# A change to a kernel

A Trainium2 kernel in Tile. Each change is traced through the code before it is run; then its result is given, and at the end why.

## The inputs

From the reference program:

~~~python
D_MODEL = 2048
BATCH = 1
SEQ = 512
DEPTH = 1
DEC_BATCH = 8
DEC_SEQ = 4
PAST_LEN = 2048
PAGE_SIZE = 128
HEAD_DIM = 64
D_CONV = D_MODEL // 2
N_HEADS = (D_MODEL // 2) // HEAD_DIM
D_ATTN = N_HEADS * HEAD_DIM
D_MIX = D_CONV + D_ATTN
CONV_A_WIDTH = 31
DIL_PATTERNS = ((128, 1), (512, 4), (2048, 16))
WIN_MAX = max(w for w, _ in DIL_PATTERNS)
ROPE_THETA = 10000.0
D_FF = 5632
FFN_CONV_WIDTH = 3
EPS = 1e-6
NEG_INF = -1e30
kernel_name = 'hymba_conformer_dilated_convffn_step'
_drawn_inputs = setup_inputs
def setup_inputs(seed: int = 0) -> dict:
    key = jax.random.key(seed)
    ks = jax.random.split(key, 26)
    def nrm(k, shape, s):
        return jax.random.normal(k, shape, jnp.float32) * s
    wb = min(WIN_MAX, PAST_LEN)
    L = DEPTH
    return {
        'x_prompt': nrm(ks[0], (BATCH, SEQ, D_MODEL), 1.0),
        'x_sample': nrm(ks[1], (DEC_BATCH, DEC_SEQ, D_MODEL), 1.0),
        'cache_win_k': nrm(ks[2], (L, DEC_BATCH, wb, N_HEADS, HEAD_DIM), 1.0),
        'cache_win_v': nrm(ks[3], (L, DEC_BATCH, wb, N_HEADS, HEAD_DIM), 1.0),
        'state_conv_a': nrm(ks[4], (L, DEC_BATCH, CONV_A_WIDTH - 1, D_CONV), 0.5),
        'state_ffn_conv': nrm(ks[5], (L, DEC_BATCH, FFN_CONV_WIDTH - 1, 2 * D_FF), 0.5),
        'c_prompt': nrm(ks[6], (BATCH, D_MODEL), 1.0),
        'c_sample': nrm(ks[7], (DEC_BATCH, D_MODEL), 1.0),
        'norm_mix_g': 1.0 + nrm(ks[8], (L, D_MODEL), 0.02),
        'norm_ffn_g': 1.0 + nrm(ks[9], (L, D_MODEL), 0.02),
        'w_ada': nrm(ks[10], (L, D_MODEL, 6 * D_MODEL), 0.5 * D_MODEL ** -0.5),
        'b_ada': nrm(ks[11], (L, 6 * D_MODEL), 0.02),
        'w_in': nrm(ks[12], (L, D_MODEL, 2 * D_CONV + 3 * D_ATTN), D_MODEL ** -0.5),
        'conv_a_w': nrm(ks[13], (L, CONV_A_WIDTH, D_CONV), CONV_A_WIDTH ** -0.5),
        'conv_a_b': nrm(ks[14], (L, D_CONV), 0.02),
        'ln_a_g': 1.0 + nrm(ks[15], (L, D_CONV), 0.02),
        'ln_a_b': nrm(ks[16], (L, D_CONV), 0.02),
        'q_norm_g': 1.0 + nrm(ks[17], (L, HEAD_DIM), 0.02),
        'k_norm_g': 1.0 + nrm(ks[18], (L, HEAD_DIM), 0.02),
        'w_out': nrm(ks[19], (L, D_MIX, D_MODEL), D_MIX ** -0.5),
        'w_up': nrm(ks[20], (L, D_MODEL, 2 * D_FF), D_MODEL ** -0.5),
        'ffn_conv_w': nrm(ks[21], (L, FFN_CONV_WIDTH, 2 * D_FF), FFN_CONV_WIDTH ** -0.5),
        'ffn_conv_b': nrm(ks[22], (L, 2 * D_FF), 0.02),
        'w_down': nrm(ks[23], (L, D_FF, D_MODEL), D_FF ** -0.5),
    }
def setup_inputs(seed=0):
    import zlib
    import numpy as np
    out = dict(_drawn_inputs(seed))
    spreads = {}
    factors = {'norm_mix_g': 2.77,
     'norm_ffn_g': 2.921,
     'conv_a_b': 8.0,
     'ln_a_g': 8.0,
     'ln_a_b': 8.0,
     'q_norm_g': 8.0,
     'k_norm_g': 2.839,
     'ffn_conv_b': 8.0}
    for name, (base, spread) in spreads.items():
        noise = np.random.default_rng([zlib.crc32(name.encode()), seed]).standard_normal(out[name].shape)
        drawn = base * np.exp(spread * noise) if base else spread * noise
        out[name] = __import__('jax').numpy.asarray(drawn.astype(out[name].dtype))
    for name, factor in factors.items():
        out[name] = (out[name] * factor).astype(out[name].dtype)
    return out
~~~

## The kernel

This version passes the check below. Parts that the changes do not touch are left out, as marked.

~~~python
from collections import deque
from contextlib import ExitStack
from functools import partial
from itertools import chain
import numpy as np
import concourse.bass as bass
import concourse.tile as tile
from concourse import mybir
F32 = mybir.dt.float32
F32R = mybir.dt.float32r
AF = mybir.ActivationFunctionType
ALU = mybir.AluOpType
AX = mybir.AxisListType
PSUM = bass.MemoryType.PSUM
P = 128
D = 2048
KT = D // P
SEQ = 512
DB = 8
DT = 4
HALF = 272
HP = 256
HS = 16
N_HEADS = 16
HD = 64
NP = N_HEADS // 2
DC = 1024
CT = DC // P
W_CONV = 31
D_FF = 5632
FT = D_FF // P
UT = 2 * FT
PAST = 2048
EPS = 1e-6
NEG = -1e30
PATTERNS = ((128, 1), (512, 4), (2048, 16))
NOLD = 896
NKEY = NOLD + DB * DT
USEG = 2 + SEQ
UW = USEG + DB * (2 + DT)
UN = UW - 2
CHUNK = 4
NCHUNK = FT // CHUNK
RAW_W = 3
RAW_S = 4
W_BUFS = 5
T_BUFS = 4
QKR = 4
XB = 1
RATE = 2.4
FRATE = 4
TAPS = 3
SIDE2 = 4
PLAN = "h1 a2 h2 a3 h3 a4 h4 a5 h5 a6 a7 h6 m s q7 n v7"
RAW_G = 4
Q = 8
YM = 3
PLAIN = 3
NFIRST = 8
FIRST = ((0, 1), (1, 1), (2, 2), (4, 2), (6, 2), (8, 2), (10, 2), (12, 2), (14, 2))
ADA_STAGES = ([(k, 16 + k, n) for k, n in FIRST] + [(32, 36, 4), (40, 44, 4)] +
              [(48 + k, 64 + k, 4) for k in (0, 4, 8, 12)] + [(80, 84, 4), (88, 92, 4)])
VISITS = ([(f % CHUNK, f + 1 - min(f + 1, CHUNK), min(f + 1, CHUNK), 0 if f == CHUNK else None)
# ... lines 64 to 67 left out
OFF_IDENT, OFF_ONES, OFF_BLK = 0, 128, 256
OFF_HMASK = 384
C_SMALL = 392
C_ROPE = 2 * 2 * HALF
C_PM = 4 * P
C_SM = NKEY
def sample_positions():
    pos = np.arange(PAST)
    keep = (pos >= PAST - 512) | (pos % 16 < DT)
    return pos[keep]
def log_mult(delta):
    m = np.zeros(delta.shape, np.int64)
    for window, dil in PATTERNS:
        m += (delta >= 0) & (delta <= window) & (delta % dil == 0)
    return np.where(m > 0, 8.0 * np.log(np.maximum(m, 1)), NEG).astype(np.float32)
def token_positions():
    s = np.tile(PAST + np.arange(DT), DB // 2)
    return np.concatenate([np.arange(256), s, np.arange(256, 512), s])
def constants():
# ... lines 87 to 96 left out
    rope = np.concatenate([np.tile(cos, (4, 1)), np.tile(np.concatenate([-sin, sin]), (2, 1))], axis=1)
# ... lines 98 to 106 left out
def build(ctx, tc, A):
    nc = tc.nc
    def pool(name, bufs=1, space=None, side=None, to=ctx):
        kw = {"name": name, "bufs": bufs}
        if space is not None:
            kw["space"] = space
        if side is not None:
            kw["side"] = side
        return to.enter_context(tc.tile_pool(**kw))
# ... lines 116 to 123 left out
    def f32(p, shape, name, **kw):
        return p.tile(shape, F32, name=name, **kw)
    def main_ps():
        return ps_main.tile([P, 2, 512], F32, name="acc")
    def halves(t):
        return t[:, :, 0:HALF]
    def pv(t):
        return t[:, :, 0:HP]
    def sv(t):
        return t[:, :, HP:HALF]
    def sv4(t):
        return t[:, :, HP:HALF].rearrange("p c (b t) -> p c b t", t=DT)
    def strided(view, dims):
        return bass.AP(view.tensor, view.offset, [list(view.ap[0])] + dims)
    def per_batch(ap):
        return ap.rearrange("p (c b o) -> p c b o", c=2, o=1).broadcast_to([P, 2, DB // 2, DT])
# ... lines 140 to 162 left out
    def raw_tile():
        return rs.tile([P, 1024], F32, name="raw_s", bufs=RAW_S)
    def load_w(src):
        raw = wp.tile([P, 1024], F32, name="raw_w", bufs=RAW_W)
        ins = nc.sync.dma_start(raw, src).ins
        return raw.rearrange("p (u a m) -> p u a m", u=2, m=P), ins
    def split_w(r3):
        hi = wp.tile([P, 4, P], F32R, name="whi", bufs=3)
        lo = wp.tile([P, 4, P], F32R, name="wlo", bufs=3)
        pace[0] = split(hi, lo, r3)
        return hi, lo
    def at(x, k):
        return [t[:, k] for t in x]
    def mm3(out, whi, wlo, xhi, xlo, start, stop):
        prods = ((whi, xhi), (whi, xlo), (wlo, xhi))
        for i, (w, x) in enumerate(prods):
            for c in range(2):
                nc.tensor.matmul(out[:, c, 0:HALF], lhsT=w, rhs=x[c],
                                 start=start and i == 0, stop=stop and i == 2)
    def mm_unit(out, src, xhi, xlo, k0, start, stop):
        raw, ins = load_w(src)
        for u in range(2):
            hi, lo = split_w(raw[:, u])
            tick(TAPS)
            for a in range(4):
                k = 4 * u + a
                mm3(out, hi[:, a, :], lo[:, a, :], at(xhi, k0 + k), at(xlo, k0 + k),
                    start and k == 0, stop and k == 7)
        return ins
    def mm_pair_unit(outs, src, xhi, xlo, k0, start, stop):
        raw, _ = load_w(src)
        for u in range(2):
            hi, lo = split_w(raw[:, u])
            for a in range(4):
                k = 2 * u + a // 2
                mm3(outs[a % 2], hi[:, a, :], lo[:, a, :], at(xhi, k0 + k), at(xlo, k0 + k),
                    start and k == 0, stop and k == 3)
    def run(*gens):
        for g in gens:
            for _ in g:
                pass
# ... lines 204 to 208 left out
    def tick(n):
        credit[0] = min(credit[0] + n, len(background))
        while credit[0] >= 1:
            credit[0] -= 1
            with tc.issue_after(pace[0]):
                background.popleft()()
    def interleave(main, side, rate):
        due = 0.0
        for n, _ in enumerate(main):
            if n % 2:
                next(pend[0], None)
            due += rate
            while due >= 1.0:
                due -= 1.0
                next(side, None)
    def ada_loads(s, get):
        n = ADA_STAGES[s][2]
        for i in range(KT * n // 4):
            t = get()
            nc.sync.dma_start(t, A[f"w_ada{s}"][i])
            yield t
    def behind(ins, rest):
        with tc.issue_after(ins):
            rest()
    def ada_stage(psp, tmp, s, loaded=None, banks=None):
# ... lines 234 to 236 left out
        ps = banks[0] if banks is not None else psp.tile([P, 512], F32, name="x", bufs=XB)
        loaded = loaded or ada_loads(s, raw_tile)
        def unit(i, t, first, last):
            for k in range(per):
                kt = per * i + k
                for j in range(groups):
                    c = w * (groups * k + j)
                    ins = nc.tensor.matmul(ps[32 * j:32 * j + 9, 0:w], lhsT=silc[:, kt, :], rhs=t[:, c:c + w],
                                           start=first and k == 0, stop=last and k == per - 1).ins
            return ins
# ... lines 247 to 257 left out
        st = tmp.tile([P, 256], F32, name="ast", bufs=1)
# ... lines 259 to 262 left out
        pt = banks[1] if banks is not None else psp.tile([P, 512], F32, name="m")
# ... lines 264 to 267 left out
        for u, t0 in enumerate((t_a, t_b)):
            nc.vector.tensor_tensor(
# ... lines 270 to 272 left out
                op=ALU.add)
    def scale_fold(base, gains, k0, n):
        m = modT[:, base + k0:base + k0 + n, :]
        nc.vector.scalar_tensor_tensor(
            m, m, 1.0, gains[:, k0:k0 + n].rearrange("p (k o) -> p k o", o=1).broadcast_to([P, n, 9]),
            op0=ALU.add, op1=ALU.mult)
    def wtile(tmp):
        return tmp.tile([P, 2, HALF], F32, name="w", bufs=W_BUFS)
    def newton(dst, r, v, tmp, add, mul):
        a = wtile(tmp)
        nc.vector.scalar_tensor_tensor(a, v, add, r, op0=ALU.add, op1=ALU.mult)
        nc.vector.scalar_tensor_tensor(a, a, mul, r, op0=ALU.mult, op1=ALU.mult)
        nc.vector.scalar_tensor_tensor(dst, a, 1.5, r, op0=ALU.add, op1=ALU.mult)
    def rstd_from(ps, n, tmp, dst):
        r = wtile(tmp)
        nc.scalar.activation(r, halves(ps), AF.Ln, bias=eps_t[:, 0:1], scale=1.0 / n)
        nc.scalar.activation(r, r, AF.Exp, scale=-0.5)
        newton(dst, r, halves(ps), tmp, n * EPS, -0.5 / n)
    def sumsq(acc, src, tmp, first):
        if first:
            nc.scalar.activation(acc, src, AF.Square)
        else:
            sq = wtile(tmp)
            nc.scalar.activation(sq, src, AF.Square)
            nc.vector.tensor_tensor(acc, acc, sq, op=ALU.add)
    def ones_sum(ps, w, src, start=True, stop=True):
        for c in range(2):
            nc.tensor.matmul(ps[:, c, 0:HALF], lhsT=w, rhs=src[:, c, :], start=start, stop=stop)
    def modulated(xk, rstd, sc, sh, hi, lo, xn):
        nc.vector.tensor_tensor(xn, xk, rstd, op=ALU.mult)
        nc.scalar.activation(pv(xn), pv(xn), AF.Identity, bias=modT[:, sh, 0:1], scale=modT[:, sc, 0:1])
        nc.vector.tensor_tensor(sv4(xn), sv4(xn), per_batch(modT[:, sc, 1:9]), op=ALU.mult)
        nc.vector.tensor_tensor(sv4(xn), sv4(xn), per_batch(modT[:, sh, 1:9]), op=ALU.add)
        if hi is None:
            return
        for c in range(2):
            split(hi[c], lo[c], xn[:, c])
    def gated_add(dst, ps, gate, tmp):
        nc.vector.scalar_tensor_tensor(pv(dst), pv(ps), modT[:, gate, 0:1], pv(dst),
                                       op0=ALU.mult, op1=ALU.add)
        t = tmp.tile([P, 2, HS], F32, name="tg", bufs=2)
        nc.vector.tensor_tensor(t.rearrange("p c (b t) -> p c b t", t=DT), sv4(ps),
                                per_batch(modT[:, gate, 1:9]), op=ALU.mult)
        nc.vector.tensor_tensor(sv(dst), sv(dst), t, op=ALU.add)
    pinned = [False]
    def pin(ins):
        return tc.keep_in_program_order(ins) if pinned[0] else ins
    def split(hi, lo, src):
        pin(nc.scalar.copy(hi, src))
        return pin(nc.vector.tensor_tensor(lo, src, hi.bitcast(F32), op=ALU.subtract)).ins
    def hl_tiles():
        return tuple(zip(*(hl_half(c) for c in range(2))))
    def hl_half(c):
        return [hlp.tile([P, KT, HALF], F32R, name=f"h{n}{c}") for n in ("hi", "lo")]
    def half_tile():
        return halfp.tile([P, 8, 2, HALF], F32, name="half")
# ... lines 329 to 344 left out
    def qkr_tile():
        return wk.tile([P, 2, HALF], F32, name="qkr", bufs=QKR)
# ... lines 347 to 358 left out
        ins = nc.scalar.activation(sq, xh[k // 8][:, k % 8], AF.Square).ins
# ... lines 360 to 362 left out
    with tc.issue_after(ins):
        nc.scalar.dma_start(rope, A["c_rope"])
        nc.scalar.dma_start(pm, A["c_pm"])
    def first_tile(t, blocks, k0, n):
        ps = main_ps()
        for a, (hi, lo) in enumerate(blocks):
            mm3(ps, hi, lo, xhi_k(k0 + a), xlo_k(k0 + a), a == 0, a == n - 1)
        if k0 == 0:
            nc.scalar.copy(part[:, t], halves(ps))
        else:
            nc.vector.tensor_tensor(part[:, t], halves(ps), part[:, t], op=ALU.add)
    def xhi_k(k):
        return at(hhi, k)
    def xlo_k(k):
        return at(hlo, k)
    def first_tiles(s, k0, n):
        for g in range(n):
            raw, _ = load_w(A[f"w_in0_{s}"][g])
            for u in range(2):
                hi, lo = split_w(raw[:, u])
                for j in range(4 // n):
                    first_tile((8 // n) * g + (4 // n) * u + j,
                               [(hi[:, n * j + a, :], lo[:, n * j + a, :]) for a in range(n)], k0, n)
                yield
    for s, (k0, n) in enumerate(FIRST):
# ... lines 388 to 397 left out
    def qk_tile(src, n, dst_new, hp):
# ... lines 399 to 406 left out
        for c in range(2):
            s_ps = psm.tile([P, 512], F32, name="m")
# ... lines 409 to 423 left out
    def attn_prompt(hp, qr, kr, vt):
        rows = [slice(HD * par, HD * par + HD) for par in range(2)]
        for qi in range(4):
            n = P * (qi + 1)
            shared = qi < 2
            def m_tile():
                return psm.tile([P, 512], F32, name="m")
            def t_tile():
                return wk.tile([P, 512], F32, name="t2k", bufs=T_BUFS)
# ... lines 433 to 444 left out
            for par, s_ps in enumerate(sps):
                p = both[:, 256 * par:256 * par + 256] if shared else t_tile()
                st = wk.tile([P, 3], F32, name="st", bufs=8)
# ... lines 448 to 479 left out
    def project(t):
        if t < 4:
            return part[:, t]
        ps = main_ps()
        mm_unit(ps, w_in[t, 0], hhi, hlo, 0, True, False)
        yield
        mm_unit(ps, w_in[t, 1], hhi, hlo, 8, False, True)
        src = wtile(wk)
        nc.scalar.copy(src, halves(ps))
        yield
        return src
    early = {}
    def q_part(hp):
        src = yield from project(3 * hp)
        early[hp] = qk_tile(src, 0, qs, hp)
    def qk_pair(hp):
        if hp not in early:
            yield from q_part(hp)
        qr = early.pop(hp)
        src = yield from project(3 * hp + 1)
        kr = qk_tile(src, 1, kn, hp)
        nc.scalar.dma_start(A["o_k_p"][hp], pv(kr))
        early[hp] = qr, kr
        heads_qk.add(hp)
    def v_part(hp):
# ... lines 505 to 508 left out
        vt = wk.tile([P, 4, P], F32, name="vt", bufs=1)
        t_ps = psm.tile([P, 512], F32, name="m")
# ... lines 511 to 517 left out
    def qkv(hp):
        return chain(qk_pair(hp), v_part(hp))
    def finish_attention():
        yield from pend[0]
    def ada_rest(stages, psp, tmp):
        for s in stages:
            yield from ada_stage(psp, tmp, s)
    def gate_tile(ps_g):
        sig = wtile(wk)
        sig_ins = nc.scalar.activation(sig, halves(ps_g), AF.Sigmoid).ins
        with tc.issue_after(sig_ins):
            nc.scalar.preload_act_table_set("natural_log_exp_and_others")
        return sig
    def conv_tile(i, ps_v, sig, g_p=None, g_s=None):
        if g_p is None:
            g_p = r2p.tile([P, 30 + SEQ], F32, name="g_p", bufs=2)
            g_s = r2p.tile([P, DB, 30 + DT], F32, name="g_s", bufs=2)
# ... lines 535 to 541 left out
        def win(j):
            return g_p[:, j:j + SEQ].rearrange("p (c n) -> p c n", c=2)
        def tap(j):
            nc.vector.scalar_tensor_tensor(pa, win(j), cw[:, i, j:j + 1], pa, op0=ALU.mult, op1=ALU.add)
        def sample(c):
            pr = wk.tile([P, 4, DT, W_CONV + 1], F32, name="t2k", bufs=T_BUFS)
            win_s = strided(g_s[:, 4 * c:4 * c + 4, :], [[30 + DT, 4], [1, DT], [1, W_CONV]])
            taps = cw[:, i, 0:W_CONV].rearrange("p (a o j) -> p a o j", a=1, o=1).broadcast_to([P, 4, DT, W_CONV])
            nc.vector.tensor_tensor(pr[:, :, :, 0:W_CONV], win_s, taps, op=ALU.mult)
            nc.vector.tensor_reduce(sv4(acc)[:, c], pr[:, :, :, 0:W_CONV], axis=AX.X, op=ALU.add)
            if c:
                nc.vector.tensor_scalar(sv(acc), sv(acc), cw[:, i, W_CONV:W_CONV + 1], None, op0=ALU.add)
                nc.scalar.dma_start(A["o_ca_s"][i], g_s)
# ... lines 555 to 558 left out
        if i:
            background.append(lambda: nc.gpsimd.tensor_tensor(asum, acc, asum if i > 1 else mixA[:, 0], op=ALU.add))
    def conv_group(i):
        sig = None
        for t in (1, 0):
            ps = main_ps()
            for h in range(2):
                mm_unit(ps, w_in[24 + 2 * i + t, h], hhi, hlo, 8 * h, h == 0, h == 1)
                if h and t:
                    sig = gate_tile(ps)
                elif h:
                    conv_tile(i, ps, sig)
                yield
    hk = NOLD // 2
    def attn_sample(j):
        while not {2 * j, 2 * j + 1} <= heads_qk:
            yield
        qb = r2p.tile([P, DB, 2, 32], F32, name="qb")
# ... lines 577 to 584 left out
        p = r2p.tile([P, NKEY], F32, name="p")
        st = wk.tile([P, 6], F32, name="sst", bufs=2)
        for h in range(2):
            w = hk + 32 * h
            s_ps = psm.tile([P, 512], F32, name="x", bufs=XB)
            for o in range(2):
                for n in range(2):
# ... lines 592 to 596 left out
                    for g in range(4):
                        nc.tensor.matmul(s_ps[32 * g:32 * g + 32, 0:hk], lhsT=qb[:, 2 * g + o, n, :],
                                         rhs=ks[g], start=o == 0 and n == 0, stop=o == 1 and n == 1,
                                         skip_group_check=True)
                    if h:
                        for g in range(4):
                            nc.tensor.matmul(s_ps[32 * g:32 * g + 32, hk:w], lhsT=qb[:, 2 * g + o, n, :],
                                             rhs=kn[:, 2 * j + n].rearrange("p c n -> p (c n)"),
                                             start=False, stop=o == 1 and n == 1, skip_group_check=True)
                yield
            nc.vector.tensor_tensor_reduce(p[:, h * hk:h * hk + w], s_ps[:, 0:w], smk[:, h * hk:h * hk + w], scale=1.0,
# ... lines 608 to 614 left out
        o_ps = psm.tile([P, 512], F32, name="x", bufs=XB)
        for kt in range(8):
            w = P if kt < 7 else 32
            if kt == 4:
                while not {2 * j, 2 * j + 1} <= heads:
                    yield
                vnew = r2p.tile([DB * DT, 1, 256], F32, name="vnew")
                t_ps = psm.tile([P, 512], F32, name="m")
                for n in range(2):
                    nc.tensor.transpose(t_ps[0:32, P * n:P * n + P], vn[:, 2 * j + n].rearrange("p c n -> p (c n)"), ident)
                nc.scalar.copy(vnew[:, 0], t_ps[0:32, 0:256])
            if kt % 4 == 0:
                t_ps = psm.tile([P, 512], F32, name="m")
                for q in range(4):
                    wq = P if kt + q < 7 else 32
                    nc.tensor.transpose(t_ps[0:wq, P * q:P * q + P], p[:, P * (kt + q):P * (kt + q) + wq], ident)
                pT = wk.tile([P, 512], F32, name="t2k", bufs=T_BUFS)
                if kt == 0:
# ... lines 633 to 644 left out
            for g in range(4):
                c0 = P * (kt % 4) + 32 * g
                nc.tensor.matmul(o_ps[32 * g:32 * g + 32, :], lhsT=pT[0:w, c0:c0 + 32], rhs=rhs[g],
                                 start=kt == 0, stop=kt == 7)
            yield
        om = wk.tile([P, 8, HD], F32, name="t2k", bufs=T_BUFS)
        nc.vector.tensor_tensor(om, o_ps.rearrange("p (h d) -> p h d", d=HD),
                                hmask.rearrange("p (h o) -> p h o", o=1).broadcast_to([P, 8, HD]), op=ALU.mult)
        od = wk.tile([P, HD], F32, name="t2k", bufs=T_BUFS)
        nc.vector.tensor_reduce(od, om.rearrange("p h d -> p d h"), axis=AX.X, op=ALU.add)
        t_ps = psm.tile([P, 512], F32, name="m")
        nc.tensor.transpose(t_ps[0:HD, 0:P], od, ident)
        src = t_ps[0:HD, 0:P].rearrange("p (c b n r t) -> p c b n r t", c=2, n=2, r=2, t=DT)
        for n in range(2):
# ... lines 659 to 674 left out
    def stages(a, b):
        return ada_rest(range(len(FIRST) + a, len(FIRST) + b), psm, wk)
# ... lines 677 to 679 left out
    def ln_mean():
        tick(len(background))
        ps = main_ps()
        ones_sum(ps, ones, asum)
        ln["mean"] = wtile(wk)
        nc.scalar.activation(ln["mean"], halves(ps), AF.Copy, scale=-1.0 / DC)
        yield
    def ln_var():
        ps = main_ps()
        for i in range(CT):
            nc.vector.tensor_tensor(mixA[:, i], mixA[:, i], ln["mean"], op=ALU.add)
            sq = wtile(wk)
            nc.scalar.activation(sq, mixA[:, i], AF.Square)
            ones_sum(ps, ones, sq, start=i == 0, stop=i == CT - 1)
        ln["rstd"] = wtile(wk)
        rstd_from(ps, DC, wk, ln["rstd"])
        yield
    def ln_apply():
        for i in range(CT):
            nc.vector.tensor_tensor(mixA[:, i], mixA[:, i], ln["rstd"], op=ALU.mult)
            ins = nc.scalar.activation(mixA[:, i], mixA[:, i], AF.Silu, bias=cw[:, i, W_CONV + 2:W_CONV + 3],
                                       scale=cw[:, i, W_CONV + 1:W_CONV + 2]).ins
        with tc.issue_after(ins):
            nc.scalar.preload_act_table_set("natural_log_exp_and_others")
        yield
# ... lines 705 to 707 left out
    mhi, mlo = hl_tiles()
    def split_mixed(k0, src):
        for i in range(0, 8, 2):
            for c in range(2):
                split(mhi[c][:, k0 + i:k0 + i + 2], mlo[c][:, k0 + i:k0 + i + 2], src[:, i:i + 2, c])
    split_mixed(0, mixA)
    x2 = [half_tile()]
    nc.scalar.dma_start(x2[0], A["xT"][:, 0:8])
    def gated(m, ps, tmp):
        gated_add(x2[m // 8][:, m % 8], ps, G1 + m, tmp)
    def first_pair(h, tmp):
        pss = [main_ps(), main_ps()]
        for q in range(2):
            mm_pair_unit(pss, A["w_out0"][2 * h + q], mhi, mlo, 8 * h + 4 * q, q == 0, q == 1)
            yield
        for j in range(2):
            gated(j, pss[j], tmp)
    def conv_half():
        yield from first_pair(0, wk)
        for m in range(2, 8):
            ps = main_ps()
            mm_unit(ps, A["w_out"][m, 0], mhi, mlo, 0, True, True)
            gated(m, ps, wk)
            yield
    side = chain(finish_attention(), side)
    interleave(conv_half(), side, SIDE2)
    run(side)
    scale_fold(SC2, g_ffn, 0, KT)
    nc.scalar.dma_start(A["o_k_n"], kn)
    nc.scalar.dma_start(A["o_v_n"], vn)
# ... lines 738 to 745 left out
    psf = pool("psf", bufs=4, space=PSUM)
    x2.append(half_tile())
    nc.scalar.dma_start(x2[1], A["xT"][:, 8:16])
    ssum2 = op.tile([P, 2, HALF], F32, name="ssum", bufs=1)
    def finished(m):
        nc.scalar.dma_start(A["o_y"][m], x2[m // 8][:, m % 8])
    def rest():
        yield from first_pair(1, op)
        for m in range(2):
            finished(m)
            sumsq(ssum2, x2[0][:, m], op, m == 0)
        for m in range(2, KT - 2):
            ps = main_ps()
            for h in range(1 if m < 8 else 0, 2):
                yield mm_unit(ps, A["w_out"][m, h], mhi, mlo, 8 * h, h == 0 or m < 8, h == 1)
            gated(m, ps, op)
            finished(m)
            sumsq(ssum2, x2[m // 8][:, m % 8], op, False)
    last_ada = len(FIRST) + 7
    raw_g = deque()
    loads = ada_loads(last_ada, lambda: og.tile([P, 1024], F32, name="raw_g", bufs=RAW_G))
    def loaded():
        while True:
            yield raw_g.popleft()
    ada = ada_stage(psf, op, last_ada, loaded(), [psf.tile([P, 512], F32, name="b") for _ in range(2)])
    for i, ins in enumerate(rest()):
        if ins is not None and i >= 2:
            if i >= 5 and i % 2:
                for _ in range(2):
                    next(ada, None)
            with tc.issue_after(ins):
                t = next(loads, None)
            if t is not None:
                raw_g.append(t)
    run(ada)
    def kept(src):
        hi = og.tile([P, 4, P], F32R, name="ghi", bufs=8)
        lo = og.tile([P, 4, P], F32R, name="glo", bufs=8)
        split(hi, lo, src)
        return hi, lo
    def mm_half(out, hi, lo, xhi, xlo, c, k0, start, stop):
        for a in range(4):
            for q, (w, x) in enumerate(((hi, xhi), (hi, xlo), (lo, xhi))):
                ins = nc.tensor.matmul(out[:, 0:HALF], lhsT=w[:, a], rhs=x[c][:, k0 + a],
                                       start=start and a == 0 and q == 0, stop=stop and a == 3 and q == 2,
                                       skip_group_check=True).ins
        return ins
    def gated_half(m, c, ps):
        dst = x2[m // 8][:, m % 8, c]
        nc.vector.scalar_tensor_tensor(dst[:, 0:HP], ps[:, 0:HP], modT[:, G1 + m, 0:1], dst[:, 0:HP],
                                       op0=ALU.mult, op1=ALU.add)
        t = op.tile([P, HS], F32, name="th", bufs=2)
        gate = modT[:, G1 + m, 1 + 4 * c:5 + 4 * c].rearrange("p (b o) -> p b o", o=1).broadcast_to([P, DB // 2, DT])
        nc.vector.tensor_tensor(t.rearrange("p (b t) -> p b t", t=DT),
                                ps[:, HP:HALF].rearrange("p (b t) -> p b t", t=DT), gate, op=ALU.mult)
        nc.vector.tensor_tensor(dst[:, HP:HALF], dst[:, HP:HALF], t, op=ALU.add)
    rstd2 = op.tile([P, 2, HALF], F32, name="rstd", bufs=1)
    def squared(m, c, first):
        sq = wtile(op)[:, c]
        nc.scalar.activation(sq, x2[m // 8][:, m % 8, c], AF.Square)
        if first:
            nc.vector.tensor_tensor(ssum2[:, c], ssum2[:, c], sq, op=ALU.add)
        return sq
    def norm_half(c, sq, ins):
        ps = bank()[:, 0:HALF]
        with tc.issue_after(ins):
            nc.tensor.matmul(ps, lhsT=ones, rhs=ssum2[:, c], start=True, stop=False)
            nc.tensor.matmul(ps, lhsT=ones, rhs=sq, start=False, stop=True)
        r, a = wtile(op)[:, c], wtile(op)[:, c]
        nc.scalar.activation(r, ps, AF.Ln, bias=eps_t[:, 0:1], scale=1.0 / D)
        nc.scalar.activation(r, r, AF.Exp, scale=-0.5)
        nc.vector.scalar_tensor_tensor(a, ps, D * EPS, r, op0=ALU.add, op1=ALU.mult)
        nc.vector.scalar_tensor_tensor(a, a, -0.5 / D, r, op0=ALU.mult, op1=ALU.mult)
        nc.vector.scalar_tensor_tensor(rstd2[:, c], a, 1.5, r, op0=ALU.add, op1=ALU.mult)
    def bank():
        return psf.tile([P, 512], F32, name="b")
    def normalized(c, h, j, n):
        x = x2[h][:, j:j + n, c]
        r = rstd2[:, c].rearrange("p (o n) -> p o n", o=1).broadcast_to([P, n, HALF])
        pin(nc.vector.tensor_tensor(x, x, r, op=ALU.mult))
        k = 8 * h + j
        xs = x[:, :, HP:HALF].rearrange("p k (b t) -> p k b t", t=DT)
        for base, alu in ((SC2, ALU.mult), (SH2, ALU.add)):
            m = modT[:, base + k:base + k + n, 1 + 4 * c:5 + 4 * c].rearrange("p k (b o) -> p k b o", o=1)
            pin(nc.vector.tensor_tensor(xs, xs, m.broadcast_to([P, n, DB // 2, DT]), op=alu))
    def shifted(c, h, j, n):
        for i in range(j, j + n):
            k = 8 * h + i
            x = x2[h][:, i, c, 0:HP]
            pin(nc.scalar.activation(x, x, AF.Identity, bias=modT[:, SH2 + k, 0:1], scale=modT[:, SC2 + k, 0:1]))
    def blocks(c, h, j, n):
        k = 8 * h + j
        split(bhi[c][:, k:k + n], blo[c][:, k:k + n], x2[h][:, j:j + n, c])
    def combine(j, n):
        b11, b12, b21, b22 = (x2[h][:, j:j + n, c] for h in range(2) for c in range(2))
        pin(nc.vector.tensor_tensor(b11, b12, b11, op=ALU.subtract))
        yield
        split(T1[0][:, j:j + n], T1[1][:, j:j + n], b11)
        yield
        pin(nc.vector.tensor_tensor(b12, b22, b12, op=ALU.subtract))
        yield
        split(T3[0][:, j:j + n], T3[1][:, j:j + n], b12)
        yield
        pin(nc.vector.tensor_tensor(b22, b22, b11, op=ALU.subtract))
        yield
        split(T2[0][:, j:j + n], T2[1][:, j:j + n], b22)
        yield
        pin(nc.vector.tensor_tensor(b21, b21, b22, op=ALU.subtract))
        yield
    copies = [(n, b, i) for n in "kv" for b in range(DB) for i in range(8)]
    def shift_cache(ins, n=1):
        for _ in range(n):
            if copies:
                name, b, i = copies.pop(0)
                with tc.issue_after(ins):
                    nc.sync.dma_start(
                        A[f"o_{name}_s"][b, i * D2D:(i + 1) * D2D].rearrange("(p f) -> p f", p=P),
                        A[f"cache_{name}"][b, DT * DC + i * D2D:DT * DC + (i + 1) * D2D].rearrange("(p f) -> p f", p=P))
    def mm1(out, whi, wlo, xhi, xlo, start, stop):
        for i, (w, x) in enumerate(((whi, xhi), (whi, xlo), (wlo, xhi))):
            nc.tensor.matmul(out[:, 0:HALF], lhsT=w, rhs=x, start=start and i == 0, stop=stop and i == 2,
                             skip_group_check=True)
    def direct(f, outs, load, step):
        for h in range(2):
            raws = [load(A["w_up"][t, h]) for t in (f, FT + f)]
            shift_cache(raws[1][1])
            for u in range(2):
                for i, (raw, _) in enumerate(raws):
                    hi, lo = split_w(raw[:, u])
                    step(h, u, i)
                    for a in range(4):
                        k = 4 * u + a
                        b1, b2 = at(bhi, 8 * h + k), at(blo, 8 * h + k)
                        for q, (w, x) in enumerate(((hi, b1), (hi, b2), (lo, b1))):
                            for c in range(2):
                                nc.tensor.matmul(outs[i][c][:, 0:HALF], lhsT=w[:, a], rhs=x[c],
                                                 start=h == 0 and k == 0 and q == 0, stop=h == 1 and k == 7 and q == 2,
                                                 skip_group_check=True)
    def halves_of(ts):
        return [[t[:, c] for c in range(2)] for t in ts]
    todo = [(c, h, j, 4) for c in range(2) for h in range(2) for j in (0, 4)]
    prep = deque()
    for n, chunk in enumerate(todo):
        prep.append((normalized, chunk))
        prep.append((shifted, chunk))
        if n:
            prep.append((blocks, todo[n - 1]))
    prep.append((blocks, todo[-1]))
    def prepare(n):
        for _ in range(min(n, len(prep))):
            step, chunk = prep.popleft()
            step(*chunk)
    def first_weights(n):
        h, u, i = n // 4, n // 2 % 2, n % 2
        if not u:
            raws[i] = load_w(A["w_up"][i * FT, h])
            if i:
                shift_cache(raws[i][1])
        return kept(raws[i][0][:, u])
    bhi, blo = [None, None], [None, None]
    keep, first, raws = [], [], [None, None]
    accs = [main_ps(), main_ps()]
    for c in range(2):
        for i, m in enumerate((KT - 2, KT - 1)):
            for h in range(2):
                raw = None
                if c == 0:
                    raw, _ = load_w(A["w_out"][m, h])
                for u in range(2):
                    n = 4 * i + 2 * h + u
                    if c == 0:
                        keep.append(kept(raw[:, u]))
                    hi, lo = keep[n]
                    ins = mm_half(accs[c][:, i], hi, lo, mhi, mlo, c, 8 * h + 4 * u, h == 0 and u == 0, h == 1 and u == 1)
                    if c and n == 1:
                        norm_half(0, sq, ins)
                        bhi[0], blo[0] = hl_half(0)
                    if c:
                        first.append(first_weights(n))
            gated_half(m, c, accs[c][:, i])
            sq = squared(m, c, i == 0)
            if c:
                finished(m)
    accs = [main_ps(), main_ps()]
    outs = [[[accs[c][:, i] for c in range(2)] for i in range(2)]]
    pinned[0] = True
    prepare(4)
    for c in range(2):
        for h in range(2):
            for u in range(2):
                for i in range(2):
                    n = 4 * h + 2 * u + i
                    hi, lo = first[n]
                    if i == 0:
                        prepare(3)
                    ins = mm_half(accs[c][:, i], hi, lo, bhi, blo, c, 8 * h + 4 * u, h == 0 and u == 0, h == 1 and u == 1)
                    if c == 0 and n == 0:
                        norm_half(1, sq, ins)
                        bhi[1], blo[1] = hl_half(1)
    hs.close()
    o2.close()
    o1.close()
    fs = ctx.enter_context(ExitStack())
    hf = pool("hf", to=fs)
    def operand(name):
        return [hf.tile([P, Q, HALF], F32R, name=name + n) for n in ("hi", "lo")]
    T1, T2, T3 = operand("t1"), operand("t2"), operand("t3")
    B11, B21, B22, T4 = ([t[c][:, k:k + 8] for t in (bhi, blo)] for c, k in ((0, 0), (0, 8), (1, 8), (1, 0)))
    fe = pool("fe", to=fs)
    fw = f32(fe, [P, UT, 4], "fw")
    nc.scalar.dma_start(fw, A["ffn_conv"])
    nraw = [0]
    def load_u(src):
        nraw[0] += 1
        if nraw[0] % 5 in (2, 4):
            raw = fe.tile([P, 1024], F32, name="raw_x", bufs=2)
            ins = nc.sync.dma_start(raw, src).ins
            return raw.rearrange("p (u a m) -> p u a m", u=2, m=P), ins
        return load_w(src)
    us = [f32(fe, [P, UW], n, bufs=1) for n in ("usg", "usv")]
    fp = None
    for t in us:
        nc.gpsimd.memset(t[:, 0:2], 0.0)
    def segments(t):
        return t[:, USEG:].rearrange("p (b w) -> p b w", w=2 + DT)
    def open_us(st_in, j):
        for i, t in enumerate(us):
            nc.scalar.copy(segments(t)[:, :, 0:2], st_in[:, 2 * j + i])
    def place(us, c, op, ps, t=None):
        prompt = us[:, 2 + HP * c:2 + HP * (c + 1)]
        sample = us[:, USEG:].rearrange("p (c b w) -> p c b w", c=2, w=2 + DT)[:, c, :, 2:]
        op(prompt, ps[:, 0:HP], t and t[:, 0:HP])
        op(sample, ps[:, HP:HALF].rearrange("p (b t) -> p b t", t=DT),
           t and t[:, HP:HALF].rearrange("p (b t) -> p b t", t=DT))
    def plus(out, ps, t):
        nc.vector.tensor_tensor(out, ps, t, op=ALU.add)
    def copied(out, ps, t):
        nc.scalar.copy(out, ps)
    def state_tile(c):
        st_in = fe.tile([P, 2 * CHUNK, DB, 2], F32, name="st_in", bufs=2)
        nc.scalar.dma_start(st_in, A["state_f"][c])
        return st_in
    def placed(outs, st_in, j):
        open_us(st_in, j)
        for t, out in zip(us, outs):
            for c in range(2):
                place(t, c, copied, out[c])
    def product(out, w, b, start, stop):
        for u in range(2):
            hi, lo = split_w(w[:, u])
            for a in range(4):
                k = 4 * u + a
                mm1(out, hi[:, a], lo[:, a], b[0][:, k], b[1][:, k], start and k == 0, stop and k == 7)
    def part_tile(name, bufs=1):
        return fe.tile([P, HALF], F32, name=name, bufs=bufs)
    def up_weights(f):
        g0, _ = load_u(A["w_up"][f, 0])
        v0, _ = load_u(A["w_up"][FT + f, 0])
        v1, ins = load_u(A["w_up"][FT + f, 1])
        shift_cache(ins)
        s1 = fe.tile([P, 1024], F32, name="sum", bufs=1).rearrange("p (u a m) -> p u a m", u=2, m=P)
        nc.vector.tensor_tensor(s1, v0, v1, op=ALU.add)
        nc.vector.tensor_tensor(v0, g0, v0, op=ALU.subtract)
        return g0, v0, v1, s1
    def up_mm(f, b1, b2, b3):
        a11, s3, a22, s1 = weights.pop(f)
        usg, usv = us
        a12, ins = load_u(A["w_up"][f, 1])
        shift_cache(ins)
        product(b1, a11, B11, True, True)
        p1 = part_tile("p1")
        nc.scalar.copy(p1, b1[:, 0:HALF])
        nc.vector.tensor_tensor(a11, s1, a11, op=ALU.subtract)
        product(b2, a12, B21, True, True)
        nc.vector.tensor_tensor(a12, a12, a11, op=ALU.subtract)
        place(usg, 0, plus, b2, p1)
        product(b1, a11, T2, False, True)
        u2 = part_tile("u2")
        nc.scalar.copy(u2, b1[:, 0:HALF])
        product(b3, s1, T1, True, True)
        p5 = fp.tile([P, HALF], F32, name="p5", bufs=1)
        nc.scalar.copy(p5, b3[:, 0:HALF])
        product(b1, s3, T3, False, True)
        u3 = part_tile("u3")
        nc.scalar.copy(u3, b1[:, 0:HALF])
        place(usv, 1, plus, p5, u3)
        product(b3, a12, B22, False, True)
        place(usg, 1, plus, b3, u2)
        product(b1, a22, T4, False, True)
        place(usv, 0, copied, b1)
    def up_conv(m, us, tails, slot):
        nc.gpsimd.tensor_copy(tails[:, slot, 0, :], us[:, SEQ:SEQ + 2])
        nc.gpsimd.tensor_copy(tails[:, slot, 1:9, :], segments(us)[:, :, DT:DT + 2])
        acc = fp.tile([P, UN], F32, name="ca", bufs=2)
        nc.scalar.activation(acc, us[:, 0:UN], AF.Identity, bias=fw[:, m, 3:4], scale=fw[:, m, 0:1])
        for j in (1, 2):
            nc.vector.scalar_tensor_tensor(acc, us[:, j:j + UN], fw[:, m, j:j + 1], acc, op0=ALU.mult, op1=ALU.add)
        return acc
    acts = {}
    def gated_act(f):
# ... lines 1046 to 1049 left out
        a = fp.tile([P, 2, HALF], F32, name="a", bufs=1)
        nc.vector.tensor_tensor(pv(a), gt[:, 0:SEQ].rearrange("p (c n) -> p c n", c=2),
                                vl[:, 0:SEQ].rearrange("p (c n) -> p c n", c=2), op=ALU.mult)
        def smp(t):
            return strided(t[:, USEG:UN], [[24, 2], [6, 4], [1, DT]])
        nc.vector.tensor_tensor(sv4(a), smp(gt), smp(vl), op=ALU.mult)
        hi = fp.tile([P, 2, HALF], F32R, name="ahi", bufs=5)
        lo = fp.tile([P, 2, HALF], F32R, name="alo", bufs=5)
# ... lines 1058 to 1060 left out
    def down(v, between=lambda: None):
        g, k0, n, extra = VISITS[v]
        if extra is not None:
            raw, _ = load_u(A["w_downx"][int(extra > 0)])
            xhi, xlo = split_w(raw[:, 0])
        for q in range(2):
            raw, ins = load_u(A["w_down"][v, q])
            if q:
                shift_cache(ins)
            pss = []
            for j in range(2):
                hi, lo = split_w(raw[:, j])
                pss.append(main_ps())
                for k in range(n):
                    ahi, alo = acts[k0 + k]
                    mm3(pss[j], hi[:, k, :], lo[:, k, :], ahi, alo, k == 0, k == n - 1 and extra is None)
                if extra is None:
                    summed(4 * g + 2 * q + j, pss[j])
            for j in range(2 if extra is not None else 0):
                ahi, alo = acts[extra]
                mm3(pss[j], xhi[:, 2 * q + j, :], xlo[:, 2 * q + j, :], ahi, alo, False, True)
                summed(4 * g + 2 * q + j, pss[j])
            if not q:
                between()
    def summed(m, ps):
        nym[0] += 1
        if spare and nym[0] % 2:
            ym = spare[nym[0] // 2 % len(spare)]
        else:
            ym = fp.tile([P, 2, HALF], F32, name="ym", bufs=YM)
        nc.scalar.activation(pv(ym), pv(ps), AF.Copy, scale=modT[:, G2 + m, 0:1])
        nc.vector.tensor_tensor(sv4(ym), sv4(ps), per_batch(modT[:, G2 + m, 1:9]), op=ALU.mult)
        nc.gpsimd.dma_start(A["o_y"][m], ym, accum_op=ALU.add)
    st_in = state_tile(0)
    tails, weights = [None], {}
    def tails_tile():
        tails[0] = fe.tile([P, 2 * CHUNK, 9, 2], F32, name="tails", bufs=2)
# ... lines 1098 to 1100 left out
    def while_sums(h, u, i):
        next(sums, None)
    outs.append([[bank(), bank()] for _ in range(2)])
    direct(1, outs[1], load_u, while_sums)
    def last_sums(h, u, i):
# ... lines 1106 to 1110 left out
        elif u == 0:
            j = 4 * i
            split(T4[0][:, j:j + 4], T4[1][:, j:j + 4], x2[1][:, j:j + 4, 0])
            if i:
                hx.close()
                fp = pool("fp", to=fs, side="right")
                pinned[0] = False
        elif i == 0:
            gated_act(0)
        else:
            weights[PLAIN] = up_weights(PLAIN)
    outs.append(halves_of([main_ps(), main_ps()]))
    direct(2, outs[2], load_u, last_sums)
    for f in range(1, PLAIN):
        placed(outs[f], st_in, f)
        gated_act(f)
    for f in range(PLAIN, FT):
# ... lines 1128 to 1135 left out
        def ahead():
            if f + 1 < FT:
                weights[f + 1] = up_weights(f + 1)
        for v in {3: (0,), 4: (1, 2)}.get(f, (f - 2,))[:-1]:
            down(v)
        if f < FT - 1:
            down({3: 0}.get(f, f - 2), ahead)
    spare.extend(t[:, 0:2 * HALF].rearrange("p (c n) -> p c n", c=2) for t in us)
    spare.append(fe.tile([P, 1024], F32, name="sum", bufs=1)[:, 0:2 * HALF].rearrange("p (c n) -> p c n", c=2))
# ... lines 1145 to 1147 left out
def tok(xp, xs):
    s = xs.reshape(DB * DT, -1)
    return np.concatenate([xp[0:256], s[0:16], xp[256:512], s[16:32]], axis=0)
def untok(y):
    p = np.concatenate([y[0:256], y[272:528]], axis=0)
    s = np.concatenate([y[256:272], y[528:544]], axis=0)
    return p, s
def chan(a, n):
    return np.asarray(a).reshape(n, P).T
def kernel(**inputs):
    import concourse.bacc as _bacc
    from concourse.bass_utils import run_bass_kernel_spmd as _run
    I = {k: np.asarray(v) for k, v in inputs.items()}
    small, rope, pm, sm = constants()
    def units(w, tiles):
        a = w.reshape(2, 8, P, -1, P)
        a = a.transpose(3, 0, 2, 1, 4)
        return np.ascontiguousarray(a[tiles].reshape(len(tiles), 2, P, 8 * P))
    xT = np.ascontiguousarray(tok(I["x_prompt"][0], I["x_sample"]).T.reshape(KT, P, 2, HALF).transpose(1, 0, 2, 3))
    c9 = np.concatenate([I["c_prompt"], I["c_sample"]], axis=0)
    cT = np.ascontiguousarray(c9.T.reshape(KT, P, 9).transpose(1, 0, 2))
    params = np.concatenate([chan(I["b_ada"][0], 96), chan(I["norm_mix_g"][0], KT), chan(I["norm_ffn_g"][0], KT),
                             np.zeros((P, 2), np.float32)], axis=1)
    conv_a = np.concatenate([I["conv_a_w"][0], I["conv_a_b"], I["ln_a_g"], I["ln_a_b"]], axis=0)
# ... lines 1172 to 1174 left out
    qk_g = np.stack([np.tile(np.roll(g, s), 2) for s in (0, HD // 2) for g in (I["q_norm_g"][0], I["k_norm_g"][0])],
                    axis=1)
    def pair_units(w, pairs):
        a = w.reshape(4, 4, P, -1, P)[:, :, :, pairs]
        return np.ascontiguousarray(a.transpose(3, 0, 2, 1, 4, 5).reshape(len(pairs), 4, P, 8 * P))
    a_tiles = [t for i in range(CT) for t in (i, CT + i)]
    qkv_tiles = [16 + 8 * n + hp for hp in range(NP) for n in range(3)]
    w_in = units(I["w_in"][0], np.array(qkv_tiles + a_tiles))
    w4 = I["w_in"][0].reshape(KT, P, -1, P)[:, :, np.array(qkv_tiles[:4] + [CT, 0, CT + 1, 1])].transpose(1, 2, 0, 3)
    w_in0 = {f"w_in0_{i}": w4[:, :, k:k + n].reshape(P, n, 1024).transpose(1, 0, 2) for i, (k, n) in enumerate(FIRST)}
    w_out0 = pair_units(I["w_out"][0], np.array([[0, 1]]))[0]
    wa = I["w_ada"][0].reshape(KT, P, 96, P)
    w_ada = {}
    for i, (t_a, t_b, n) in enumerate(ADA_STAGES):
        per = 4 // n
        a = np.concatenate([wa[:, :, t:t + n] for t in (t_a, t_b)], axis=2).reshape(KT // per, per, P, 2 * n * P)
        w_ada[f"w_ada{i}"] = a.transpose(0, 2, 1, 3).reshape(KT // per, P, 1024)
    w_out = units(I["w_out"][0], np.arange(16))
# ... lines 1193 to 1196 left out
    for v, (g, k0, n, extra) in enumerate(VISITS):
# ... lines 1198 to 1230 left out
    aps = {k: nc.dram_tensor(k, a.shape, mybir.dt.from_np(a.dtype), kind="ExternalInput").ap()
           for k, a in arrays.items()}
    for k, s in outs.items():
        aps[k] = nc.dram_tensor(k, s, F32, kind="ExternalOutput").ap()
# ... lines 1235 to 1237 left out
    R = {k: np.asarray(r[k]) for k in outs}
    yp, ys = untok(R["o_y"].reshape(D, 2 * HALF).T)
    def heads(a):
        return np.ascontiguousarray(a.reshape(DC, SEQ).T.reshape(1, 1, SEQ, N_HEADS, HD))
    def new_rows(a):
        return a.reshape(2, HD, NP, DB, DT).transpose(3, 4, 2, 0, 1).reshape(DB, DT, N_HEADS, HD)
    def window(old, new):
        return np.concatenate([old.reshape(DB, PAST - DT, N_HEADS, HD), new_rows(new)], axis=1)[None]
# ... lines 1246 to 1256 left out
~~~

## The check

Each version is built for the chip and then run in the instruction-level simulator with its race detector on. The run must end, and the outputs must be finite and agree with the reference within bounds. A version can fail by a data race, a semaphore race, a deadlock, NaN or inf, wrong values, a read of memory that it has not written, or a refusal by the build. The simulator fills memory that was never written with NaN and refuses most reads of bytes that still belong to an earlier tile. Tile gives a tile its slot at its first write; tiles of one tag take their slots in the order in which the code first writes them, while other ready work may be reordered; a deadlock over slots is found when the kernel is built.

## Change 1, to the kernel above

~~~diff
--- before.py
+++ after.py
@@ -786,9 +786,9 @@
     def mm_half(out, hi, lo, xhi, xlo, c, k0, start, stop):
         for a in range(4):
             for q, (w, x) in enumerate(((hi, xhi), (hi, xlo), (lo, xhi))):
-                ins = nc.tensor.matmul(out[:, 0:HALF], lhsT=w[:, a], rhs=x[c][:, k0 + a],
-                                       start=start and a == 0 and q == 0, stop=stop and a == 3 and q == 2,
-                                       skip_group_check=True).ins
+                ins = pin(nc.tensor.matmul(out[:, 0:HALF], lhsT=w[:, a], rhs=x[c][:, k0 + a],
+                                           start=start and a == 0 and q == 0, stop=stop and a == 3 and q == 2,
+                                           skip_group_check=True)).ins
         return ins
     def gated_half(m, c, ps):
         dst = x2[m // 8][:, m % 8, c]
@@ -905,23 +905,26 @@
     bhi, blo = [None, None], [None, None]
     keep, first, raws = [], [], [None, None]
     accs = [main_ps(), main_ps()]
+    for m in (KT - 2, KT - 1):
+        for h in range(2):
+            raw, _ = load_w(A["w_out"][m, h])
+            keep += [kept(raw[:, u]) for u in range(2)]
     for c in range(2):
         for i, m in enumerate((KT - 2, KT - 1)):
             for h in range(2):
-                raw = None
-                if c == 0:
-                    raw, _ = load_w(A["w_out"][m, h])
                 for u in range(2):
                     n = 4 * i + 2 * h + u
-                    if c == 0:
-                        keep.append(kept(raw[:, u]))
                     hi, lo = keep[n]
+                    pinned[0] = bool(c) and n == 0
                     ins = mm_half(accs[c][:, i], hi, lo, mhi, mlo, c, 8 * h + 4 * u, h == 0 and u == 0, h == 1 and u == 1)
                     if c and n == 1:
                         norm_half(0, sq, ins)
                         bhi[0], blo[0] = hl_half(0)
                     if c:
                         first.append(first_weights(n))
+                        pinned[0] = True
+                        prepare({2: 2, 4: 2, 5: 1, 6: 3}.get(n, 0))
+                    pinned[0] = False
             gated_half(m, c, accs[c][:, i])
             sq = squared(m, c, i == 0)
             if c:
@@ -929,14 +932,13 @@
     accs = [main_ps(), main_ps()]
     outs = [[[accs[c][:, i] for c in range(2)] for i in range(2)]]
     pinned[0] = True
-    prepare(4)
     for c in range(2):
         for h in range(2):
             for u in range(2):
                 for i in range(2):
                     n = 4 * h + 2 * u + i
                     hi, lo = first[n]
-                    if i == 0:
+                    if i == 0 and (c or n):
                         prepare(3)
                     ins = mm_half(accs[c][:, i], hi, lo, bhi, blo, c, 8 * h + 4 * u, h == 0 and u == 0, h == 1 and u == 1)
                     if c == 0 and n == 0:
~~~

### Trace

1. The diff, hunk by hunk.
- Hunk 1: the matmuls of `mm_half` pass through `pin`, so they are kept in program order when `pinned[0]` is true. It writes `accs` (tag `acc`) only.
- Hunk 2a: the four `load_w(A["w_out"][m, h])` and eight `kept` splits move ahead of the `c` loop. Tags `raw_w` (3 slots), `ghi`, `glo` (8 slots each).
- Hunk 2b: `pinned[0]` is true for the `mm_half` at c=1, n=0. After each `first_weights(n)` comes `prepare` with 2, 2, 1, 3 steps at n=2, 4, 5, 6. It touches `x2`, `rstd2`, `modT`, `bhi`, `blo`, and indirectly the DMA to `o_y`.
- Hunk 3: `prepare(4)` is removed, and `prepare(3)` is skipped at c=0, n=0.

2. The hoisted loads. Is there a slot cycle? The fourth `raw_w` load needs the first one's slot, which frees after its two splits. Those write `ghi`/`glo` tiles 0 and 1, which are free. Eight `kept` tiles fill `bufs=8` exactly. `first_weights(n)` takes a ninth and later tile, each after `mm_half` at c=1 has read `keep[n]` for the last time, since `first.append` follows that `mm_half`. `keep` order is m, h, u, giving index `4*i + 2*h + u`, which equals `n`. Slots and indices hold.

3. The `prep` queue by hand. `todo` is t0=(0,0,0,4), t1=(0,0,4,4), t2=(0,1,0,4), t3=(0,1,4,4), t4..t7 the same with c=1. The queue is: 1 N0, 2 S0, 3 N1, 4 S1, 5 B0, 6 N2, 7 S2, 8 B1, 9 N3, 10 S3, 11 B2, 12 N4, 13 S4, 14 B3, 15 N5, 16 S5, 17 B4, 18 N6, 19 S6, 20 B5, 21 N7, 22 S7, 23 B6, 24 B7 (N `normalized`, S `shifted`, B `blocks`).

4. The new schedule in the first loop at c=1. n=2: N0, S0. n=4: N1, S1. n=5: B0. n=6: N2, S2, B1. `normalized` reads `rstd2[:, 0]`, written by `norm_half(0, sq, ins)` at n=1, before n=2. `bhi[0], blo[0] = hl_half(0)` is also set at n=1, before B0. Both names exist in time.

5. Slot of `hhi0`/`hlo0`. The new `bhi[0]` shares the tag `hhi0` with `mhi[0]`. Its first write, B0 at c=1, n=5, needs `mhi[0]` released. `mm_half` reads `x[c]`, so at c=1 it reads only `mhi[1]`; the last reader of `mhi[0]` is at c=0, n=7. B0 therefore waits on nothing that follows it.

6. In-place writes to `x2` against `finished`. `normalized` overwrites `x2[h][:, j:j+n, c]`; `finished(m)` sends `x2[m // 8][:, m % 8]`, both halves, to `o_y`. The raw residual must leave before it is normalised.
- N0, N1 touch `x2[0][:, 0:8, 0]`, tiles m=0..7, sent in `rest()`.
- N2 touches `x2[1][:, 0:4, 0]`, m=8..11, sent in `rest()` (range 2..13).
- N3 touches `x2[1][:, 4:8, 0]`, m=12..15. `finished(14)` comes after n=3 at c=1, and `finished(15)` after n=7. The eight early steps end at item 8, B1, so N3 (item 9) is not reached in the first loop.
Every early write follows the DMA read in program order, and Tile tracks that write-after-read. One step more at n=6 would have corrupted tile 15; the count 2+2+1+3=8 stops short of it.

7. Do the early writes disturb other readers? At c=1, `gated_half(m, 1)` and `squared(m, 1)` touch `x2[1][:, 6 or 7, 1]`, half 1 only. N2 and S2 write half 0, indices 0..3. These are disjoint. `ssum2[:, 1]` was summed over tiles 0..13 in `rest()` from unmodified data.

8. The second loop, c=0. `mm_half` reads `bhi[0][:, 8h+4u : +4]`.
- n=0: no `prepare`; it needs k=0..3, B0, done. Then `norm_half(1, sq, ins)` and `hl_half(1)`. `sq` is still the `squared(15, 1)` tile.
- n=2: `prepare(3)` gives N3, S3, B2; it needs k=4..7, B1, done.
- n=4: N4, S4, B3; it needs k=8..11, B2, done. N4 reads `rstd2[:, 1]`, written at n=0.
- n=6: N5, S5, B4; it needs k=12..15, B3, done. B4 writes `bhi[1]`, set at n=0, with `mhi[1]` last read in the first loop.
The skip at n=0 matters: N4 lands after `norm_half(1)` regardless, at n=4.

9. The second loop, c=1. n=0: N6, S6, B5, needs B4. n=2: N7, S7, B6, needs B5. n=4: B7, needs B6 (k=8..11). n=6: queue empty, needs B7. The total is 8+9+7=24, the whole queue. Each block is written before its first read, and each chunk runs N, S, B in that order.

10. Does pinning close a cycle? The Trainium skill does not say how `keep_in_program_order` is realised. Taking it as an edge that holds an instruction to its place in program order, every such edge points from an earlier instruction to a later one. A cycle then needs a wait that points forward, such as a slot released by a later instruction. Those waits:
- `ghi`/`glo` for `first[n]`: released by `mm_half` at c=1, n, earlier. Its split is pinned only at n=0, where `pinned[0]` is true.
- `raw_w` in `first_weights`: loads occur at n=0, 1, 4, 5. The raw of n=0 is split at n=0 and 2, that of n=1 at n=1 and 3. The n=4 load finds both finished. At most two are live, of three slots.
- `acc`: second-loop `accs[0]` is first written after `gated_half(15, 1)`, the last reader of the earlier pair.
- `w` tag: between `sq` of (15, c) and `norm_half`, at most `sq`, `r`, `a` and one more are live, below `W_BUFS = 5`; `prepare` steps allocate no `w` tile.
- `b` tag: one `bank()` per `norm_half`, unchanged in count.
No forward wait appears.

11. TensorE order and PSUM. `norm_half(0)` is issued after the n=1 matmul through `issue_after`, into its own bank. Pinned matmuls at c=1, n=0 open the group on `accs[1][:, 0]` with `start` on the first; `accs[c][:, i]` is one 2 KiB bank per i. The Trainium skill, "PSUM — Partial Sum Buffer", states that matmuls start and complete in issue order and that a first matmul clears written-bits only in its own bank, so the groups stay separate. In the second loop the i=0 and i=1 groups alternate across different banks, now all pinned in program order, with the opening matmul first.

12. `pinned[0]` state. It is reset to false before `gated_half`, and set true before the second loop. `last_sums` clears it later; some of its lines are left out. `mm_half` has no further caller in the printed lines. No tile, tag size or operand type is new, so space and legality are unchanged; `bhi[0]` reuses an existing slot.

13. Weighing. No fault was found in data order, slots or PSUM groups. The riskiest new access is the early in-place `normalized` on `x2[1]` while tile 15 is not yet sent; `prepare({2: 2, 4: 2, 5: 1, 6: 3}.get(n, 0))` closes it by ending at B1, leaving N3 to follow `finished(15)`. The remaining risk is a scheduling deadlock at build from pinned order combined with slots, for which step 10 found no forward wait. The forecast is a pass.

Verdict before the run: it passes the check (chance of passing: 80 in 100).

### Result

The version passed the check.

## Why change 1 passed

A near version read memory that it had not written, or went out of bounds:

~~~text
RuntimeError: Attempt to read data for sbuf tensor hhi1_11883 (id: 1361) accessed memory that's potentially conflicting with
  - hhi1_9420 (line 326, 
~~~

From that version to this one:

~~~diff
--- before.py
+++ after.py
@@ -787,7 +787,7 @@
         for a in range(4):
             for q, (w, x) in enumerate(((hi, xhi), (hi, xlo), (lo, xhi))):
-                ins = nc.tensor.matmul(out[:, 0:HALF], lhsT=w[:, a], rhs=x[c][:, k0 + a],
-                                       start=start and a == 0 and q == 0, stop=stop and a == 3 and q == 2,
-                                       skip_group_check=True).ins
+                ins = pin(nc.tensor.matmul(out[:, 0:HALF], lhsT=w[:, a], rhs=x[c][:, k0 + a],
+                                           start=start and a == 0 and q == 0, stop=stop and a == 3 and q == 2,
+                                           skip_group_check=True)).ins
         return ins
     def gated_half(m, c, ps):
@@ -892,6 +892,4 @@
             prep.append((blocks, todo[n - 1]))
     prep.append((blocks, todo[-1]))
-    prep[3], prep[4] = prep[4], prep[3]
-    prep[2], prep[3], prep[4] = prep[2], prep[4], prep[3]
     def prepare(n):
         for _ in range(min(n, len(prep))):
@@ -908,15 +906,15 @@
     keep, first, raws = [], [], [None, None]
     accs = [main_ps(), main_ps()]
+    for m in (KT - 2, KT - 1):
+        for h in range(2):
+            raw, _ = load_w(A["w_out"][m, h])
+            keep += [kept(raw[:, u]) for u in range(2)]
     for c in range(2):
         for i, m in enumerate((KT - 2, KT - 1)):
             for h in range(2):
-                raw = None
-                if c == 0:
-                    raw, _ = load_w(A["w_out"][m, h])
                 for u in range(2):
                     n = 4 * i + 2 * h + u
-                    if c == 0:
-                        keep.append(kept(raw[:, u]))
                     hi, lo = keep[n]
+                    pinned[0] = bool(c) and n == 0
                     ins = mm_half(accs[c][:, i], hi, lo, mhi, mlo, c, 8 * h + 4 * u, h == 0 and u == 0, h == 1 and u == 1)
                     if c and n == 1:
@@ -926,6 +924,6 @@
                         first.append(first_weights(n))
                         pinned[0] = True
-                        prepare({2: 2, 4: 2, 5: 1, 6: 2}.get(n, 0))
-                        pinned[0] = False
+                        prepare({2: 2, 4: 2, 5: 1, 6: 3}.get(n, 0))
+                    pinned[0] = False
             gated_half(m, c, accs[c][:, i])
             sq = squared(m, c, i == 0)
@@ -941,5 +939,5 @@
                     n = 4 * h + 2 * u + i
                     hi, lo = first[n]
-                    if i == 0 and n:
+                    if i == 0 and (c or n):
                         prepare(3)
                     ins = mm_half(accs[c][:, i], hi, lo, bhi, blo, c, 8 * h + 4 * u, h == 0 and u == 0, h == 1 and u == 1)
~~~

The weakest place is the count of `prepare` steps against the reads of `bhi`/`blo` in `mm_half`. The rule comes from the code: each `blocks` step must be traced before the matmuls that read it.

`prep` has 24 items, and the first write of `bhi[1]`, `blocks` of chunk (1,0,0,4), is item 17. Here the first loop takes 2+2+1+3=8 items and c=0 of the second loop takes 9, so item 17 precedes the read at c=1, n=0. The count of 8 also stops short of item 9, which would normalise tile 15 before `finished(15)`.

The near version had `6: 2`, so 7 early items and 16 by the end of c=0. Its `if i == 0 and n:` then skipped `prepare(3)` at c=1, n=0 as well. `mm_half` read the new `hhi1` tile before any write to it. That fits the message: `hhi1_11883` conflicts with `hhi1_9420`, likely the earlier `mhi[1]` under the same tag.

By hand count either `6: 3` or `(c or n)` alone would close that gap (not run). The original kernel was protected by `prepare(4)` and an unskipped `prepare(3)`.

On a chip. No chip run of this version is shown, and a pass in the simulator leaves that open.

The trace in hindsight. The forecast was right. Steps 8 and 9 decided it: item 17 lands at c=0, n=6, and 8+9+7=24 recounts correctly.

Step 8's "The skip at n=0 matters" is false. Without the skip N4 (item 12) would fall at n=2, still after `norm_half(1)` at n=0 (not run).

Step 10 rested on a guess about `keep_in_program_order`. Step 5 and the `acc` line of step 10 rested on the slot counts of `hlp` and `ps_main`, which are left out. The result settles that the pinned order builds without a slot deadlock. Step 13 ranked `finished(15)` as the riskiest access, while the near version broke on the write-before-read of `bhi[1]`.

To carry over. When a change moves the points where a queue of preparation steps is drained, number the queue and recount, for every trip of every loop that shares the skip condition, that each block's write is popped before its first read. Check also that no in-place step is popped before the store of the raw data.
